# A change to a kernel

A Trainium2 kernel in Tile. Each change is traced through the code before it is run; then its result is given, and at the end why.

## The inputs

From the reference program:

~~~python
D_MODEL = 1024
BATCH = 1
SEQ = 256
DEPTH = 2
CHUNK = 64
N_A_LAYERS = DEPTH // 2
N_B_LAYERS = DEPTH - N_A_LAYERS
N_DENSE_FFN = (DEPTH + 1) // 2
N_MOE_FFN = DEPTH // 2
DEEPNORM_ALPHA = (2.0 * DEPTH) ** 0.25
DEEPNORM_BETA = (8.0 * DEPTH) ** -0.25
LN_EPS = 1e-5
RET_HEADS = 4
RET_QK_DIM = D_MODEL // RET_HEADS
RET_V_WIDTH = 2 * D_MODEL
RET_V_DIM = RET_V_WIDTH // RET_HEADS
RET_IN_WIDTH = 2 * D_MODEL + 2 * RET_V_WIDTH
ROPE_BASE = 10000.0
SB_HEADS = 16
SB_HEAD_DIM = D_MODEL // SB_HEADS
SB_QBLOCK = 128
D_FF = 2816
N_EXPERTS = 8
TOP_K = 2
D_EXPERT = 3584
D_MIX = D_MODEL
ATTN_WIDTH = D_MIX // 2
ATTN_HEAD_DIM = 64
ATTN_HEADS = ATTN_WIDTH // ATTN_HEAD_DIM
DILATED_PATTERNS = ((128, 1), (512, 4), (2048, 16))
ROPE_THETA = 10000.0
MLSTM_WIDTH = D_MIX - ATTN_WIDTH
MLSTM_HEADS = 4
MLSTM_HEAD_DIM = MLSTM_WIDTH // MLSTM_HEADS
MLSTM_CHUNK = 128
MLSTM_CONV = 5
PROJ_COLS = 3 * ATTN_WIDTH + 4 * MLSTM_WIDTH + 4 * MLSTM_HEADS
FFN_CONV = 3
def setup_inputs(seed=0):
    out = dict(first_inputs(seed))
    for name, value in second_inputs(seed + 1).items():
        if name != "x":
            out[name + "_2"] = value
    return out
def setup_inputs(seed=0):
    import zlib
    import numpy as np
    out = dict(_drawn_inputs(seed))
    spreads = {}
    factors = {'mlstm_conv_b_2': 2.986, 'mlstm_head_g_2': 2.669, 'ffn_post_g_2': 3.598}
    for name, (base, spread) in spreads.items():
        noise = np.random.default_rng([zlib.crc32(name.encode()), seed]).standard_normal(out[name].shape)
        drawn = base * np.exp(spread * noise) if base else spread * noise
        out[name] = __import__('jax').numpy.asarray(drawn.astype(out[name].dtype))
    for name, factor in factors.items():
        out[name] = (out[name] * factor).astype(out[name].dtype)
    return out
~~~

## The kernel

This version passes the check below. Parts that the changes do not touch are left out, as marked.

~~~python
import math
from contextlib import ExitStack
import numpy as np
import concourse.bass as bass
import concourse.tile as tile
from concourse import mybir
from concourse._compat import with_exitstack
F32 = mybir.dt.float32
F32R = mybir.dt.float32r
BF = mybir.dt.bfloat16
I32 = mybir.dt.int32
U32 = mybir.dt.uint32
AF = mybir.ActivationFunctionType
OP = mybir.AluOpType
PSUM = bass.MemoryType.PSUM
S, D = 256, 1024
# ... lines 17 to 22 left out
FT = 22
E = 8
SL = 7
UNIT = 2048
class Stream:
    def __init__(self, nc, pool, pairs, raws, units):
        self.nc, self.pool, self.units, self.pairs = nc, pool, units, pairs
        self.free = [(pool, "raw%d" % i, len(units)) for i in range(raws)]
# ... lines 31 to 34 left out
        self.free = slots + self.free
# ... lines 36 to 42 left out
    def load(self):
        s = self.slot()
        if s is None or self.n_load >= len(self.units):
# ... lines 46 to 51 left out
    def split_h(self):
# ... lines 53 to 56 left out
        self.nc.scalar.activation(h, self.rt[i][0], AF.Copy)
# ... lines 58 to 60 left out
    def split_l(self):
# ... lines 62 to 68 left out
        eng.tensor_tensor(l, r, h.bitcast(F32), op=OP.subtract)
# ... lines 70 to 74 left out
    def advance(self):
        while self.split_h():
            self.split_l()
        while self.split_l():
            pass
        while self.load():
            pass
# ... lines 82 to 95 left out
def half(f):
    return slice(f * 512, f * 512 + 512)
class Net:
# ... lines 99 to 107 left out
        self.ps = pool("ps", 1, space=PSUM)
        ctx.enter_context(tc.manual_schedule())
    def prepare(self, units):
        self.W = Stream(self.nc, self.ring, self.PAIRS, self.RAWS, units)
    def psA(self):
        return self.ps.tile([128, 2, 512], F32, tag="A", name="pa", bufs=2)
    def psP(self, shape, dt=F32):
        return self.ps.tile(shape, dt, tag="P", name="pp", bufs=4)
# ... lines 116 to 121 left out
    def consts(self):
# ... lines 123 to 126 left out
        self.slot = self.load(gl, a["c_slot"], [128, 128], "slot")
# ... lines 128 to 135 left out
        nc.gpsimd.tensor_tensor(self.wr[:, :, E:], wr, self.wr[:, :, :E].bitcast(F32), op=OP.subtract)
# ... lines 137 to 150 left out
    def split(self, h, l, src, eng=None):
        self.nc.scalar.activation(h, src, AF.Copy)
        (eng or self.nc.vector).tensor_tensor(l, src, h.bitcast(F32), op=OP.subtract)
# ... lines 154 to 159 left out
    def projA(self):
        h, l = self.get8()
        ps = self.psP([128, 2, S])
# ... lines 163 to 173 left out
    def projB(self):
        w = self.get8()
        ps = self.psP([128, 2, 256])
# ... lines 177 to 180 left out
    def out_unit(self, acc, w, yh, yl, u, t, first, last):
        h, l = (x.rearrange("p (k c) -> p k c", k=2) for x in w)
        s = tok(t)
        for kk in range(2):
            k = 2 * u + kk
            for i, (x, ww) in enumerate(((yh, h), (yh, l), (yl, h))):
                for f in range(2):
                    self.nc.tensor.matmul(acc[:, f, :], lhsT=x[:, k, s], rhs=ww[:, kk, half(f)],
                                          start=(first and kk == 0 and i == 0), stop=(last and kk == 1 and i == 2))
    def proj_out(self, yh, yl, n, joint):
        accs = [self.psA(), self.psA()]
        m = 4
        for u in range(n - m):
            w = self.W.get()
            for t in range(2):
                self.out_unit(accs[t], w, yh, yl, u, t, u == 0, False)
            self.W.done()
            self.W.advance()
        self.tail(accs, [(yh, yl, u) for u in range(n - m, n)], n == m, joint)
    def tail(self, accs, items, first, joint, hooks=()):
        m = len(items)
        ws = [self.W.get() for _ in range(m)]
        for i, (yh, yl, u) in enumerate(items):
            if i < len(hooks):
                hooks[i]()
            self.out_unit(accs[0], ws[i], yh, yl, u, 0, first and i == 0, i == m - 1)
        self.W.advance()
        joint.stats(0, accs[0])
        accs[1] = accs[1] or self.psA()
        for i, (yh, yl, u) in enumerate(items):
            self.out_unit(accs[1], ws[i], yh, yl, u, 1, first and i == 0, i == m - 1)
# ... lines 212 to 214 left out
            if i in (0, m - 2):
                self.W.advance()
        joint.stats(1, accs[1])
        if joint.order[-1] is not None:
            self.W.advance()
    def head(self, joint, n=4):
        ws, ps = [], []
        for i in range(n):
# ... lines 223 to 225 left out
            ps.append(self.psP([128, 2, 256]))
            self.tokB(ps[i], ws[i], 0)
        self.W.pool_of = (0, 1)
# ... lines 229 to 232 left out
    def features(self, first, n, pool):
        nc, last = self.nc, None
        def copied(ps):
            x = pool.tile([128, 2, 256], F32, tag="fl", name="fl", bufs=2)
            nc.scalar.activation(x, ps, AF.Copy)
            return x
        def flip(x):
            pt = self.psP([128, 2, S])
# ... lines 241 to 245 left out
        for ps in first:
            x = copied(ps)
            if last is not None:
# ... lines 249 to 251 left out
        ps = self.projA()
# ... lines 253 to 256 left out
    def rstd(self, var, eps, scale, n=1, tag="rs"):
        sd = self.small(n, tag + "_sd")
        self.nc.scalar.activation(sd, var, AF.Sqrt, bias=eps, scale=scale)
# ... lines 260 to 262 left out
    def start(self):
        nc, a = self.nc, self.a
        self.xh, self.xl = self.new_xT()
        W = self.W
# ... lines 267 to 269 left out
        for p in range(4):
            s = half(p)
            nc.sync.dma_start(xr[:, s], a["xT"][:, s])
            nc.sync.dma_start(t[:, s], W.units[0][:, s])
        for p in range(4):
            s = half(p)
            self.split(fh[:, s], fl[:, s], xr[:, s])
            self.split(h[:, s], l[:, s], t[:, s])
        W.ht[0] = (h, l)
        W.free += [sx, sw]
        W.n_load = W.n_h = W.n_l = 1
        W.advance()
        nc.sync.dma_start(self.new_x(), a["x"])
    def rotary(self, ps, out, cos, sin, scale, pool):
# ... lines 284 to 286 left out
        for t, cs in ((t1, cos), (t2, sin)):
            nc.vector.scalar_tensor_tensor(t, ps, scale, cs[:, None, :].to_broadcast([128, 2, S]),
                                           op0=OP.mult, op1=OP.mult)
        nc.gpsimd.tensor_tensor(out[:, 0, :], t1[:, 0, :], t2[:, 1, :], op=OP.subtract)
        nc.gpsimd.tensor_tensor(out[:, 1, :], t2[:, 0, :], t1[:, 1, :], op=OP.add)
    def retention(self):
        nc, tc, a = self.nc, self.tc, self.a
        W = self.W
        with tc.tile_pool(name="r1", bufs=1) as p, tc.tile_pool(name="r2", bufs=2) as w:
# ... lines 296 to 302 left out
            def scores(h):
                ps = self.psP([128, 384])
# ... lines 305 to 310 left out
                nc.vector.tensor_tensor(sc[:, h, :], ps, dec[:, h, :], op=OP.mult)
            on = {}
            def pv(h, t):
                ps = self.psP([128, 512])
                vs = half(h)
# ... lines 316 to 320 left out
                st = self.sm.tile([128, 6], F32, tag="st1", name="st1")
                nc.vector.bn_stats(st, ps)
                mv = self.small(2, "mv")
                nc.vector.bn_aggr(mv, st)
                r = self.rstd(mv[:, 1:2], self.eps_ln, 1.0)
                on[h, t] = w.tile([128, 512], F32, tag="wk", name="on")
                nc.vector.tensor_scalar(on[h, t], ps, mv[:, 0:1], r, op0=OP.subtract, op1=OP.mult)
            def tr(h, t):
                o = on.pop((h, t))
                ps = self.psP([128, 4, 128])
                for j in range(4):
                    nc.tensor.transpose(ps[:, j, :], o[:, tok(j)], self.ident)
                nc.scalar.activation(onT[:, 4 * h:4 * h + 4, tok(t)], ps, AF.Copy)
            for i in range(2):
                for h in range(RH):
                    ps = self.projA()
                    self.rotary(ps, qk[:, i, h], cs[:, 0, :], cs[:, 1, :], 1.0, w)
                    W.advance()
            nc.scalar.preload_act_table_set("sqrt_and_others")
            todo = []
            for h in range(RH):
                for u in range(2):
                    ps = self.projB()
                    c = h * 512 + u * 256
                    nc.scalar.activation(v[:, :, c:c + 256], ps, AF.Copy)
# ... lines 346 to 355 left out
                    W.advance()
# ... lines 357 to 360 left out
            yh = p.tile([128, 16, S], F32R, tag="b0", name="yh")
            yl = p.tile([128, 16, S], F32R, tag="b1", name="yl")
            for j in range(8):
# ... lines 364 to 369 left out
                sg = w.tile([128, 2, S], F32, tag="wk", name="sg")
                nc.scalar.activation(sg, ps, AF.Silu)
                nc.vector.tensor_tensor(sg, sg, onT[:, 2 * j:2 * j + 2, :], op=OP.mult)
                self.split(yh[:, 2 * j:2 * j + 2, :], yl[:, 2 * j:2 * j + 2, :], sg)
                W.advance()
            self.proj_out(yh, yl, 8, joint)
            return joint
    def ffn(self, joint0):
        nc, tc, W = self.nc, self.tc, self.W
        with tc.tile_pool(name="f1", bufs=1) as p, tc.tile_pool(name="f2", bufs=2) as w:
            joint = LayerNorm(self, p, w, 1)
            yh = p.tile([128, FT, S], F32R, name="yh")
            yl = p.tile([128, FT, S], F32R, name="yl")
            for j, ps in enumerate(self.features(self.head(joint0), FT, w)):
                if j == 0:
                    nc.scalar.preload_act_table_set("silu_and_others")
                sg = w.tile([128, S], F32, tag="sg", name="sg")
                nc.scalar.activation(sg, ps[:, 0, :], AF.Silu)
                nc.vector.tensor_tensor(sg, sg, ps[:, 1, :], op=OP.mult)
                self.split(yh[:, j, :], yl[:, j, :], sg)
                W.advance()
            self.proj_out(yh, yl, FT // 2, joint)
            return joint
    def stick(self, joint0):
        nc, tc, a, W = self.nc, self.tc, self.a, self.W
# ... lines 395 to 412 left out
        def z(c):
            A = self.psA()
# ... lines 415 to 422 left out
            nc.scalar.activation(e, e, AF.Exp, scale=-1.0)
            nc.scalar.activation(e, e, AF.Ln, bias=1.0)
            nc.vector.scalar_tensor_tensor(e, A[:, :, :384], 0.0, e, op0=OP.max, op1=OP.add)
            d = e.rearrange("p j (b t) -> p j b t", b=3)[:, :, 0::2, :]
            nc.gpsimd.tensor_tensor(d, d, mask[:, None, None, :].to_broadcast([128, 2, 2, 128]), op=OP.mult)
# ... lines 428 to 446 left out
        def pv(c):
            x = wt.pop(c)
            ps = self.psP([128, S])
# ... lines 450 to 458 left out
        for u in range(3):
            nc.scalar.activation(v[:, :, u * 256:u * 256 + 256], next(first), AF.Copy)
            W.advance()
        kx = w.tile([128, 2, 384], F32, tag="w", name="kx")[:, :, :256]
        nc.scalar.activation(kx, next(first), AF.Copy)
        nc.scalar.preload_act_table_set("natural_log_exp_and_others")
        for u in range(1, 8):
            W.advance()
            ps = self.projA()
            if u == 1:
                pk = self.psP([128, 2, S])
# ... lines 470 to 472 left out
                nc.scalar.activation(kT[:, :2, :], pk, AF.Copy)
            i = u // 2
            nc.scalar.activation((qT if u % 2 else kT)[:, 2 * i:2 * i + 2, :], ps, AF.Copy,
                                 scale=0.125 if u % 2 else 1.0)
# ... lines 477 to 484 left out
        W.advance()
        wv, ps = self.get8(), self.psP([128, 2, 256])
# ... lines 487 to 492 left out
        nc.scalar.activation(v[:, :, 768:], ps, AF.Copy)
# ... lines 494 to 502 left out
        self.tail([self.psA(), None], [(oh, ol, u) for u in range(4)], True, joint,
                  [lambda: None, lambda: between(7), last])
        return joint
    def open_moe(self):
        W = self.W
        self.mp = p = self.span.enter_context(self.tc.tile_pool(name="m1", bufs=1))
        self.moe_i = i = W.n_get
        end = i + 6 * E * SL
# ... lines 511 to 513 left out
    def moe(self, joint0):
        nc, tc, a, W = self.nc, self.tc, self.a, self.W
        with self.span:
            p, o = self.mp, self.shared
            end = self.moe_i + 6 * E * SL
# ... lines 519 to 537 left out
            def logits(t):
                ps = self.psP([2 * E, 128])
                self.mm3(ps, [(self.wr[:, k, :], x[:, k, tok(t)]) for k in range(KC) for x in (self.xh, self.xl)])
                nc.scalar.activation(lt[:, t, :], ps, AF.Copy)
                ps = self.psP([128, E])
                nc.tensor.matmul(ps, lhsT=lt[:, t, :], rhs=self.fold, start=True, stop=True)
                nc.scalar.activation(lg[:, t, :], ps, AF.Copy)
            def route(t):
# ... lines 546 to 550 left out
                nc.vector.tensor_tensor(sel[:, t, :], s1[:, 0, t, :], s1[:, 1, t, :], op=OP.add)
            logits(0)
            joint0.trans(1)
            for t in range(2):
                nc.scalar.activation(x3h[:, t, :], self.x[:, t, :], AF.Copy)
            nc.gpsimd.tensor_tensor(x3l[:, 0, :], self.x[:, 0, :], x3h[:, 0, :].bitcast(F32), op=OP.subtract)
# ... lines 557 to 561 left out
            nc.vector.tensor_tensor(x3l[:, 1, :], self.x[:, 1, :], x3h[:, 1, :].bitcast(F32), op=OP.subtract)
            route(1)
            ps = self.psP([128, 3, E])
# ... lines 565 to 569 left out
            nc.vector.scalar_tensor_tensor(posm, ps[:, :2, :], 1.0, sel, op0=OP.add, op1=OP.mult)
            nc.vector.tensor_scalar(posm, posm, -1.0, None, op0=OP.add)
            def onehot(dst, e, base):
                for t in range(2):
                    if base:
                        nc.vector.tensor_scalar(dst[:, t], slot, float(base), posm[:, t, e:e + 1],
                                                op0=OP.add, op1=OP.is_equal)
                    else:
                        nc.vector.tensor_scalar(dst[:, t], slot, posm[:, t, e:e + 1], None, op0=OP.is_equal)
            PM, XG = {}, {}
            def onehots(pr):
                PM[pr] = p.tile([128, 2, 2, 128], F32R, tag="PM", name="PM", bufs=2)
                for i in range(2):
                    onehot(PM[pr][:, :, i], 2 * pr + i, 0)
            onehots(0)
            nc.vector.tensor_reduce(mc, ps[:, 2, :], axis=mybir.AxisListType.X, op=OP.max)
            nc.vector.tensor_copy(mci, mc)
            def gather(dh, dl, src, n, kk):
                for x, d, eng in ((x3h, dh, 0), (x3l, dl, 1)):
                    q = self.psP([128, 2, n])
                    for j in range(2):
                        k = 2 * kk + j
                        for t in range(2):
                            nc.tensor.matmul(q[:, j, :], lhsT=x[:, t, tok(k)], rhs=src(t),
                                             start=(t == 0), stop=(t == 1))
                    if eng:
                        nc.vector.tensor_copy(d[:, 2 * kk:2 * kk + 2, :], q)
                    else:
                        nc.scalar.activation(d[:, 2 * kk:2 * kk + 2, :], q, AF.Copy)
            def gather_step(pr, kk):
                if kk == 0:
                    XG[pr] = self.new_xT() if pr % 2 else (
                        o.tile([128, KC, S], F32R, tag="kT", name="xgh"),
                        p.tile([128, KC, S], F32R, tag="xgl", name="xgl"))
                gather(XG[pr][0], XG[pr][1], lambda t: PM[pr][:, t], 256, kk)
            acc = self.x
            nc.vector.tensor_tensor(pw[:, :, 0:1], top[:, :, 1:2], top[:, :, 0:1], op=OP.subtract)
            def gates():
                nc.scalar.preload_act_table_set("exp_and_others")
                nc.scalar.activation(pw[:, :, 0:1], pw[:, :, 0:1], AF.Exp)
                nc.scalar.preload_act_table_set("silu_and_others")
                nc.vector.tensor_scalar(pw[:, :, 1:2], pw[:, :, 0:1], 1.0, None, op0=OP.add)
                nc.vector.reciprocal(pw[:, :, 2:3], pw[:, :, 1:2])
                nc.vector.tensor_tensor(pw[:, :, 3:4], pw[:, :, 0:1], pw[:, :, 2:3], op=OP.mult)
                for t in range(2):
                    nc.vector.tensor_scalar(gate[:, t, :], s1[:, 0, t, :], pw[:, t, 2:3], None, op0=OP.mult)
                    nc.vector.scalar_tensor_tensor(gate[:, t, :], s1[:, 1, t, :], pw[:, t, 3:4], gate[:, t, :],
                                                   op0=OP.mult, op1=OP.add)
                nc.gpsimd.tensor_scalar(acc, acc, ALPHA, None, op0=OP.mult)
            def slot_gate(dst, src, e):
                q = self.psP([128, 1])
                for t in range(2):
                    nc.tensor.matmul(q, lhsT=src[:, t].bitcast(F32), rhs=gate[:, t, e:e + 1],
                                     start=(t == 0), stop=(t == 1))
                nc.scalar.activation(dst, q, AF.Copy)
            def back(dst, src):
                q = self.psP([128, 2, 128])
                for t in range(2):
                    nc.tensor.transpose(q[:, t, :], src[:, t].bitcast(F32), self.ident)
                nc.scalar.activation(dst, q, AF.Copy)
            def mm_in(q, xh, xl, h, l, k0, nk=4):
                h = h.rearrange("p (k c) -> p k c", k=nk)
                l = l.rearrange("p (k c) -> p k c", k=nk)
                for kk in range(nk):
                    k = k0 + kk
                    for i, (x, ww) in enumerate(((xh, h), (xh, l), (xl, h))):
                        nc.tensor.matmul(q, lhsT=x[:, k, :], rhs=ww[:, kk, :], start=(k == 0 and i == 0),
                                         stop=(k == KC - 1 and i == 2))
            def mm_out(A, hh, hl, h, l, s, k0, nk=2):
                h = h.rearrange("p (k c) -> p k c", k=nk)
                l = l.rearrange("p (k c) -> p k c", k=nk)
                for kk in range(nk):
                    k = k0 + kk
                    for i, (x, ww) in enumerate(((hh, h), (hh, l), (hl, h))):
                        for f in range(2):
                            nc.tensor.matmul(A[:, f, :], lhsT=x[:, k, :], rhs=ww[:, kk, half(f)],
                                             start=(s == 0 and k == 0 and i == 0),
                                             stop=(s == SL - 1 and k == 3 and i == 2))
            def act(g, u, y):
                nc.scalar.activation(y, g, AF.Silu)
                nc.vector.tensor_tensor(y, y, u, op=OP.mult)
                return y
            def parts():
                return [p.tile([128, 4, 128], F32R, tag=x, name=x) for x in ("hh", "hl")]
            def turn(y, hh, hl):
                q = self.psP([128, 4, 128])
                for j in range(4):
                    nc.tensor.transpose(q[:, j, :], y[:, tok(j)], self.ident)
                self.split(hh, hl, q)
# ... lines 659 to 677 stand in the diff
                ov_w, ov_x = (x.rearrange("p k s -> p (k s)") for x in self.new_xT())
                ov_h, ov_l = ov_w[:, :D], ov_w[:, D:]
                gh, gl = (ov_x[:, i * D:i * D + D].rearrange("p (k s) -> p k s", k=KC) for i in range(2))
                P2 = p.tile([128, 2, 2, 128], F32R, tag="PM", name="P2", bufs=2)[:, :, 0]
                T2 = p.tile([128, 2, 128], F32R, tag="PT", name="T2")
                hh, hl = parts()
                A = self.psA()
                def unit(ap, i):
                    nc.sync.dma_start(ov_r, ap[:, i * D:i * D + D])
                    self.split(ov_h, ov_l, ov_r)
                    return ov_h, ov_l
                with tc.If(most > 128):
                    for e in range(E):
                        onehot(P2, e, 128)
                        back(T2, P2)
                        sg = sgate[:, E + e:E + e + 1]
                        slot_gate(sg, P2, e)
                        for kk in range(4):
                            gather(gh, gl, lambda t: P2[:, t], 128, kk)
                        for s in range(SL):
                            gu = []
                            for i in range(2):
                                q = self.psP([128, 512])
                                for j in range(4):
                                    mm_in(q, gh, gl, *unit(a["moe_w_in"][e, s, i, j // 2], j % 2), 2 * j, 2)
                                gu.append(q)
                            turn(act(*gu, ov_r[:, :512]), hh, hl)
                            for j in range(4):
                                mm_out(A, hh, hl, *unit(a["moe_w_out"][e, s, j // 2], j % 2), s, j, 1)
                        yh, yl = scaled(A, sg)
                        for t in range(2):
                            combine(T2, yh, yl, t)
            prev = part = A = None
            PT = {}
            for st in [(e, s) for e in range(E) for s in range(SL)] + [None]:
                if st is not None:
                    e, s = st
                    if st == (4, 2):
                        overflow()
                    if st == (0, 0):
                        gather_step(0, 0)
                    xh, xl = (t[:, :, tok(e % 2)] for t in XG[e // 2])
                    g = self.psP([128, 512])
                    for hf in range(2):
                        if st == (0, 0):
                            for kk in range(2 * hf + (hf == 0), 2 * hf + 2):
                                gather_step(0, kk)
                        mm_in(g, xh, xl, *W.get(), 4 * hf)
                        W.done()
                        if hf or st != (0, 0):
                            W.advance()
                if st == (0, 0):
                    gates()
                if prev is not None:
                    hh, hl = parts()
                    turn(prev[2], hh, hl)
                if part is not None and s == 1:
                    combine(*part, 0)
                if st is not None:
                    u = self.psP([128, 512])
                    for hf in range(2):
                        mm_in(u, xh, xl, *W.get(), 4 * hf)
                        W.done()
                        W.advance()
                    y = act(g, u, self.sm.tile([128, 512], F32, tag="z", name="y"))
                    if st == (E - 1, 1):
                        joint = MoeNorm(self, o, p, 3, 0)
                    if part is not None and s == 1:
                        combine(*part, 1)
                        part = None
                    if s == 2:
                        PT[e] = p.tile([128, 2, 128], F32R, tag="PT", name="PT")
                        back(PT[e], PM[e // 2][:, :, e % 2])
                        slot_gate(sgate[:, e:e + 1], PM[e // 2][:, :, e % 2], e)
                    if e % 2 == 1 and e < E - 1:
                        if s == 2:
                            onehots(e // 2 + 1)
                        elif s > 2:
                            gather_step(e // 2 + 1, s - 3)
                if prev is not None:
                    pe, psl, _ = prev
                    if psl == 0:
                        A = self.psA()
# ... lines 761 to 771 stand in the diff
            joint.trans(0)
            W.pool_of = (1, 2)
            combine(*part, 1)
            joint.stats(1, acc[:, 1, :])
            W.advance()
            return joint
    def hybrid(self, l, joint0):
        nc, tc, a, W = self.nc, self.tc, self.a, self.W
        with tc.tile_pool(name="h1", bufs=1) as p, tc.tile_pool(name="h2", bufs=2) as w:
            mix = p.tile([128, 2, 512], F32, name="mix")
            wg = mix.rearrange("p t c -> p (t c)")[:, :KC * 100].rearrange("p (k c) -> p k c", k=KC)
            nc.gpsimd.dma_start(wg, a["w_gate"][l])
            con = self.load(p, a["c_hyb"], [128, 7, 128], "con")
            bias = con[:, :4, :].rearrange("p (t s) c -> p t (s c)", t=2)
            cm, negid = con[:, 4:6, :], con[:, 6, :]
            lay = self.load(p, a["conv5"][l], [128, 49], "lay")
            cw = lay[:, :48].rearrange("p (c k) -> p c k", k=6)
            gbias = lay[:100, 48:49]
            hg = p.tile([128, 512], F32, name="hg")
            nc.gpsimd.dma_start(hg, bcast(a["head_g"][l], 512))
            cs = self.rot2
            gs = p.tile([128, 2, KC, 100], F32R, tag="at", name="gs")
            gh, gl = gs[:, 0], gs[:, 1]
            negm = p.tile([128, 2, 128], BF, name="negm")
            qk = p.tile([128, 2, 4, S], F32, tag="qk", name="qk")
            v = p.tile([128, 2, 512], F32, name="v")
            mqk = p.tile([128, 8, S], F32, tag="mqk", name="mqk")
            va = p.tile([128, 2, 4, 129], F32, tag="va", name="va")
            nc.gpsimd.memset(va[:, :, :, 128:129], 1.0)
            sg = p.tile([128, 2, 512], F32, tag="sg", name="sg")
            ya = [p.tile([128, 4, S], F32R, name=x) for x in ("yh", "yl")]
            M = p.tile([36, S], F32, name="M")
            tmp = p.tile([36, S], F32, name="tmp")
            cols = p.tile([128, 2, 2, 36], F32, name="gcols")
            li, B = (mix[:36, 0, i * S:i * S + S] for i in range(2))
            def prepare():
                self.split(gh, gl, wg)
                nc.scalar.activation(negm, cm, AF.Copy)
            def gating():
                ps = self.psP([100, S])
                self.mm3(ps, [q for k in range(KC) for q in (
                    (gh[:, k, :], self.xh[:, k, :]), (gh[:, k, :], self.xl[:, k, :]),
                    (gl[:, k, :], self.xh[:, k, :]))])
                lf = mix[64:100, 0, :S]
                lt = mix[64:100, 0, S:2 * S]
                nc.scalar.preload_act_table_set("natural_log_exp_and_others")
                nc.vector.tensor_scalar(li, ps[:36, :], gbias[:36], None, op0=OP.add)
                nc.vector.tensor_scalar(lf, ps[64:, :], gbias[64:], None, op0=OP.add)
                nc.vector.scalar_tensor_tensor(lt, lf, -1.0, lf, op0=OP.mult, op1=OP.max)
                nc.scalar.activation(lt, lt, AF.Exp, scale=-1.0)
                nc.scalar.activation(lt, lt, AF.Ln, bias=1.0)
                nc.vector.scalar_tensor_tensor(lf, lf, 0.0, lt, op0=OP.min, op1=OP.subtract)
                nc.gpsimd.memset(B, 0.0)
                nc.gpsimd.memset(M, 0.0)
                def scan(o, x, r, op):
                    nc.vector.tensor_tensor_scan(o[0:4, :], x[r:r + 4, :], x[r:r + 4, :], 0.0,
                                                 op0=op, op1=OP.bypass)
                    y = x[r + 32:r + 36, ::-1]
                    nc.vector.tensor_tensor_scan(o[32:36, ::-1], y, y, 0.0, op0=op, op1=OP.bypass)
                scan(B, mix[:, 0, :S], 64, OP.add)
                nc.vector.tensor_tensor(li, li, B, op=OP.subtract)
                scan(M, mix[:, 0, :S], 0, OP.max)
                nc.vector.tensor_tensor(tmp, B, M, op=OP.add)
                nc.scalar.activation(tmp, tmp, AF.Exp, scale=-1.0)
            def columns():
                ps = self.psP([128, 2, 2, 36])
                for i, src in enumerate((li, tmp)):
                    for t in range(2):
                        nc.tensor.transpose(ps[:, i, t, :], src[:, tok(t)], self.ident[:36, :36])
                nc.vector.tensor_copy(cols, ps)
            at = p.tile([128, 4, 2, S], F32, tag="at", name="at")
            dn = {}
            def rotated(ps):
                x = w.tile([128, 2, 4, 2, 32], F32, tag="cv", name="ro")
                t1, t2 = (w.tile([128, 2, 8, 32], F32, tag="wk", name=n) for n in ("t1", "t2"))
                for t, i in ((t1, 0), (t2, 1)):
                    nc.vector.tensor_tensor(t, ps.rearrange("p t (h d) -> p t h d", d=32),
                                            cs[:, :, i, None, :].to_broadcast([128, 2, 8, 32]), op=OP.mult)
                t1, t2 = (t.rearrange("p t (h i) d -> p t h i d", i=2) for t in (t1, t2))
                nc.vector.tensor_tensor(x[:, :, :, 0, :], t1[:, :, :, 0, :], t2[:, :, :, 1, :], op=OP.subtract)
                nc.vector.tensor_tensor(x[:, :, :, 1, :], t2[:, :, :, 0, :], t1[:, :, :, 1, :], op=OP.add)
                return x.rearrange("p t h i d -> p t (h i d)")
            def flip(dst, x, c=0, scale=1.0):
                ps = self.psP([128, 2, S])
# ... lines 856 to 860 left out
                else:
                    nc.scalar.activation(dst[0], ps, AF.Copy, scale=scale)
            def attend(n):
                A = self.psA()
# ... lines 865 to 875 left out
                if n > 0:
                    nc.scalar.activation(at[:, 2 + (n - 1) % 2], A[:, 0, :].rearrange("p (t s) -> p t s", t=2), AF.Copy)
# ... lines 878 to 881 left out
                for t in range(2):
                    nc.vector.tensor_tensor_reduce(x[:, t, :], ps[:, t, :], bias[:, t, :], 1.0, -3e38, op0=OP.add,
                                                   op1=OP.max, accum_out=m[:, t:t + 1])
                nm = self.small(2, "nm")
                nc.vector.tensor_scalar(nm, m, -1.0, None, op0=OP.mult)
# ... lines 887 to 889 left out
            def normalise(n):
# ... lines 891 to 893 left out
                nc.vector.tensor_tensor(x, x, d[:, :, None].to_broadcast([128, 2, S]), op=OP.mult)
            def pv(c):
                ps = self.psP([128, S])
# ... lines 897 to 903 left out
            def gates(h):
                A = self.psA()
# ... lines 906 to 922 left out
            def mscores(h):
                ps = self.psP([128, 2, S])
# ... lines 925 to 928 left out
                for i, c0, c1, t, s0 in ((0, 0, 256, 0, 0), (0, 256, 384, 1, 128), (1, 0, 128, 0, 0),
                                         (1, 128, 384, 1, 0)):
                    nc.vector.scalar_tensor_tensor(x[:, i, c0:c1], ps[:, t, s0:s0 + c1 - c0], k, x[:, i, c0:c1],
                                                   op0=OP.mult, op1=OP.mult)
            ssq = p.tile([128, 8], F32, name="ssq")
            def mout(h):
                x = Dt.pop(h)
                A = [self.psP([128, 2, 129]) for _ in range(2)]
# ... lines 937 to 954 left out
                for t in range(2):
                    y = mix[:, t, tok(h)]
                    nc.vector.tensor_scalar(y, o(0, t)[:, :128], r[:, 0, t:t + 1], None, op0=OP.mult)
                    nc.vector.scalar_tensor_tensor(y, o(1, t)[:, :128], r[:, 1, t:t + 1], y, op0=OP.mult, op1=OP.add)
                    j = w.tile([128, 128], BF, tag="junk1", name="junk1")
                    nc.scalar.activation(j, y, AF.Square, accum_out=ssq[:, 2 * h + t:2 * h + t + 1])
            def conv(ps, i, u):
                y = w.tile([128, 2, S], F32, tag="cv", name="cv")
                ks = [cw[:, 4 * i + 2 * u + c, :] for c in range(2)]
                for c, k in enumerate(ks):
                    nc.scalar.activation(y[:, c, :], ps[:, c, :], AF.Identity, scale=k[:, 2:3], bias=k[:, 5:6])
                return ps, y, ks, mqk[:, 4 * i + 2 * u:4 * i + 2 * u + 2, :]
            def taps(ps, y, ks, dst):
                for j, (o, s) in ((0, (slice(2, S), slice(0, S - 2))), (1, (slice(1, S), slice(0, S - 1))),
                                  (3, (slice(0, S - 1), slice(1, S))), (4, (slice(0, S - 2), slice(2, S)))):
                    for c, k in enumerate(ks):
                        nc.vector.scalar_tensor_tensor(y[:, c, o], ps[:, c, s], k[:, j:j + 1], y[:, c, o],
                                                       op0=OP.mult, op1=OP.add)
                th = w.tile([128, 2, S], F32, tag="wk", name="th")
                nc.scalar.activation(th, y, AF.Tanh, scale=0.5)
                return dst, th, y
            def silu(dst, th, y):
                nc.vector.scalar_tensor_tensor(dst, th, 1.0, y, op0=OP.add, op1=OP.mult)
# ... lines 978 to 980 left out
            def mnorm():
                nc.scalar.preload_act_table_set("sqrt_and_others")
                nc.scalar.activation(rs, ssq, AF.Sqrt, scale=4.0 / 128, bias=eps4)
                nc.vector.reciprocal(rs, rs)
            def gated(i, ps):
                c = slice(256 * i, 256 * i + 256)
                nc.scalar.activation(sg[:, :, c], ps, AF.Tanh, scale=0.5)
                nc.vector.scalar_tensor_tensor(sg[:, :, c], sg[:, :, c], 1.0,
                                               hg[:, None, c].to_broadcast([128, 2, 256]), op0=OP.add, op1=OP.mult)
            def mfinal(i):
                for h in (2 * i, 2 * i + 1):
                    for t in range(2):
                        y = mix[:, t, tok(h)]
                        nc.vector.scalar_tensor_tensor(y, y, rs[:, 2 * h + t:2 * h + t + 1], sg[:, t, tok(h)],
                                                       op0=OP.mult, op1=OP.mult)
# ... lines 996 to 1001 left out
            for u in range(14):
# ... lines 1003 to 1014 left out
                elif u in (4, 8):
                    i = u // 8
                    nc.scalar.activation(v[:, :, i * 256:i * 256 + 256], ps, AF.Copy)
                elif u in (7, 11):
                    i = u // 11
                    nc.scalar.activation(va[:, :, 2 * i:2 * i + 2, :128], ps.rearrange("p t (h d) -> p t h d", h=2),
                                         AF.Copy)
# ... lines 1022 to 1035 left out
                if u == 3:
                    W.advance()
# ... lines 1038 to 1042 left out
                if u not in (3, 13):
                    W.advance()
# ... lines 1045 to 1050 left out
            self.tail([self.psA(), self.psA()], [(*ya, 0), (*ya, 1), (*ym, 0), (*ym, 1)], True, joint,
                      [lambda: mfinal(1), lambda: normed(0), lambda: normed(1)])
            return joint
    def conv_ffn(self, l, joint0):
        nc, tc, a, W = self.nc, self.tc, self.a, self.W
        with tc.tile_pool(name="c1", bufs=1) as p, tc.tile_pool(name="c2", bufs=2) as w:
            joint = RmsNorm(self, p, w, a["ffn_post_g"][l], a["mix_pre_g"][1] if l == 0 else None)
            cw = self.load(p, a["conv3"][l], [128, 2 * FT, 4], "cw")
            yh = p.tile([128, FT, S], F32R, name="yh")
            yl = p.tile([128, FT, S], F32R, name="yl")
            for j, ps in enumerate(self.features(self.head(joint0), FT, w)):
# ... lines 1062 to 1064 left out
                for c in range(2):
                    k = cw[:, j + c * FT, :]
                    nc.scalar.activation(u[:, c, :], ps[:, c, :], AF.Identity, scale=k[:, 1:2], bias=k[:, 3:4])
                for c in range(2):
                    k = cw[:, j + c * FT, :]
                    nc.vector.scalar_tensor_tensor(u[:, c, 1:], ps[:, c, :S - 1], k[:, 0:1], u[:, c, 1:],
                                                   op0=OP.mult, op1=OP.add)
                    nc.vector.scalar_tensor_tensor(u[:, c, :S - 1], ps[:, c, 1:], k[:, 2:3], u[:, c, :S - 1],
                                                   op0=OP.mult, op1=OP.add)
# ... lines 1074 to 1076 left out
                nc.vector.tensor_tensor(u[:, 0, :], u[:, 0, :], u[:, 1, :], op=OP.mult)
                if more:
                    W.split_l()
                self.split(yh[:, j, :], yl[:, j, :], u[:, 0, :])
                W.advance()
            W.pool_of = (1, 3)
            self.proj_out(yh, yl, FT // 2, joint)
            return joint
class Joint:
# ... lines 1086 to 1093 left out
    def begin(self):
# ... lines 1095 to 1097 left out
        n.W.pool_of, n.W.order = (1, 1), [x for x in self.order if x is not None]
        self.nc.scalar.preload_act_table_set("sqrt_and_others")
        self.src = {}
    def trans(self, t):
# ... lines 1102 to 1105 left out
        for f in range(2):
            q = n.psA()[:, 0, :].rearrange("p (b c) -> p b c", b=4) if t else n.psP([128, 4, 128])
# ... lines 1108 to 1111 left out
    def flat(self, acc):
        return acc if len(acc.shape) == 2 else acc.rearrange("p a b -> p (a b)")
class LayerNorm(Joint):
# ... lines 1115 to 1117 left out
    def norm(self, z, dst, t):
        n, nc = self.n, self.nc
        mv = n.small(2, "mv")
        nc.vector.bn_aggr(mv, self.st)
        r = n.rstd(mv[:, 1:2], n.eps_ln, 1.0)
        for f in range(2):
            s = half(f)
            nc.vector.scalar_tensor_tensor(z[:, s], z[:, s], mv[:, 0:1], self.g[:, s], op0=OP.subtract, op1=OP.mult)
            nc.vector.scalar_tensor_tensor(dst[:, s], z[:, s], r, self.b[:, s], op0=OP.mult, op1=OP.add)
    def stats(self, t, acc):
# ... lines 1128 to 1130 left out
        acc = self.flat(acc)
        z = n.sm.tile([128, D], F32, tag="z", name="z")
        self.st = n.sm.tile([128, 2, 6], F32, tag="st", name="st")
        for f in range(2):
            s = half(f)
            nc.vector.scalar_tensor_tensor(z[:, s], self.xo[:, t, s], ALPHA, acc[:, s], op0=OP.mult, op1=OP.add)
            nc.vector.bn_stats(self.st[:, f, :], z[:, s])
        self.norm(z, self.xn[:, t, :], t)
        self.src[t] = self.xn[:, t, :]
class PreNorm:
    def pre(self, t):
# ... lines 1142 to 1145 left out
        for f in range(2):
            nc.scalar.activation(junk[:, half(f)], x[:, half(f)], AF.Square, accum_out=ss[:, f:f + 1])
        nc.vector.tensor_tensor(ss[:, 2:3], ss[:, 0:1], ss[:, 1:2], op=OP.add)
        r = n.rstd(ss[:, 2:3], n.eps_rms, 1.0 / D)
        z = n.sm.tile([128, D], F32, tag="z", name="z")
        for f in range(2):
            s = half(f)
            nc.vector.scalar_tensor_tensor(z[:, s], x[:, s], r, self.g2[:, s], op0=OP.mult, op1=OP.mult)
        self.src[t] = z
class MoeNorm(LayerNorm, PreNorm):
# ... lines 1156 to 1162 left out
    def stats(self, t, acc):
# ... lines 1164 to 1166 left out
        self.st = n.sm.tile([128, 2, 6], F32, tag="st", name="st")
        for f in range(2):
            nc.vector.bn_stats(self.st[:, f, :], acc[:, half(f)])
        self.norm(acc, self.xn[:, t, :], t)
        self.pre(t)
class RmsNorm(Joint, PreNorm):
    def __init__(self, net, p, w, post, pre, tag="jg"):
        super().__init__(net, p, w)
        if pre is None:
# ... lines 1176 to 1178 left out
    def stats(self, t, acc):
# ... lines 1180 to 1182 left out
        acc = self.flat(acc)
        z = n.sm.tile([128, D], F32, tag="z", name="z")
        ss = n.small(1, "ss")
        nc.scalar.activation(z, acc, AF.Square, accum_out=ss)
        r = n.rstd(ss, n.eps_rms, 1.0 / D)
        for f in range(2):
            s = half(f)
            nc.vector.scalar_tensor_tensor(z[:, s], acc[:, s], r, self.g[:, s], op0=OP.mult, op1=OP.mult)
            nc.vector.tensor_tensor(self.xn[:, t, s], z[:, s], self.xo[:, t, s], op=OP.add)
            if self.g2 is None:
                nc.sync.dma_start(n.a["out"][tok(t), s], self.xn[:, t, s])
        if self.g2 is not None:
            self.pre(t)
    def trans(self, t):
        if self.g2 is not None:
            super().trans(t)
def unit_list(a):
# ... lines 1200 to 1207 left out
    for st in [(e, s) for e in range(E) for s in range(SL)] + [None]:
        if st:
            m += [a["moe_w_in"][st[0], st[1], i, h] for i in range(2) for h in range(2)]
        if prev:
            m += [a["moe_w_out"][prev[0], prev[1], h] for h in range(2)]
        prev = st
# ... lines 1214 to 1266 left out
def layout(i):
    con = np.ascontiguousarray
    def cols(w, order=None):
        n = w.shape[1] // 128
        w = w.reshape(KC, 128, n, 128)
        if order is not None:
# ... lines 1273 to 1289 left out
    w = i["moe_w_in"][0].reshape(E, 2, 4, 128, 2, SL, 512)
    o["moe_w_in"] = con(w.transpose(0, 5, 4, 1, 3, 2, 6)).reshape(E, SL, 2, 2, 128, UNIT)
    w = i["moe_w_out"][0].reshape(E, SL, 2, 2, 128, D)
    o["moe_w_out"] = con(w.transpose(0, 1, 2, 4, 3, 5)).reshape(E, SL, 2, 128, UNIT)
# ... lines 1294 to 1330 left out
~~~

## The check

Each version is built for the chip and then run in the instruction-level simulator with its race detector on. The run must end, and the outputs must be finite and agree with the reference within bounds. A version can fail by a data race, a semaphore race, a deadlock, NaN or inf, wrong values, a read of memory that it has not written, or a refusal by the build. The simulator fills memory that was never written with NaN and refuses most reads of bytes that still belong to an earlier tile. Tile gives a tile its slot at its first write; tiles of one tag take their slots in the order in which the code first writes them, while other ready work may be reordered; a deadlock over slots is found when the kernel is built. The race detector takes semaphore waits and drains, with what follows from them, as order. Queue order serves between TensorE's matmuls and transposes, except in the row-tile case below; on another engine it does not order a compute instruction's write after an earlier compute instruction's read, whatever the distance. It also counts as data races, when nothing orders them, two engines on one PSUM bank and 32-partition quadrant, reads included; two matmuls from different row tiles of one tiling mode into one bank and quadrant; and two Pool instructions in which different Q7 cores both read or both write the same 16 partitions, the cores being counted from each operand's start partition. A wait on an engine's compute instruction covers its earlier compute instructions. Most reads of SBUF or PSUM bytes last written under another tensor's name are refused, padding included.

## Change 1, to the kernel above

~~~diff
--- before.py
+++ after.py
@@ -659,19 +659,16 @@
             def scaled(A, sg):
                 yy = p.tile([128, 2, D], F32R, tag="yy", name="yy")
                 yh, yl = yy[:, 0, :], yy[:, 1, :]
-                for f in range(2):
-                    s = half(f)
-                    nc.scalar.activation(yh[:, s], A[:, f, :], AF.Copy, scale=sg)
-                    nc.vector.scalar_tensor_tensor(yl[:, s], A[:, f, :], sg, yh[:, s].bitcast(F32),
-                                                   op0=OP.mult, op1=OP.subtract)
+                q = A.rearrange("p f c -> p (f c)")
+                nc.scalar.activation(yh, q, AF.Copy, scale=sg)
+                nc.vector.scalar_tensor_tensor(yl, q, sg, yh.bitcast(F32), op0=OP.mult, op1=OP.subtract)
                 return yh, yl
             def combine(P, yh, yl, t):
+                q = self.psA()
                 for f in range(2):
-                    q = self.psP([128, 512])
                     for i, y in enumerate((yh, yl)):
-                        nc.tensor.matmul(q, lhsT=P[:, t, :], rhs=y[:, half(f)], start=(i == 0), stop=(i == 1))
-                    o = acc[:, t, half(f)]
-                    nc.vector.tensor_tensor(o, q, o, op=OP.add)
+                        nc.tensor.matmul(q[:, f, :], lhsT=P[:, t, :], rhs=y[:, half(f)], start=(i == 0), stop=(i == 1))
+                nc.vector.tensor_tensor(acc[:, t, :], q.rearrange("p f c -> p (f c)"), acc[:, t, :], op=OP.add)
             def overflow():
                 most = nc.values_load(mci[0:1, 0:1], min_val=0, max_val=2 * S)
                 ov_r = self.sm.tile([128, D], F32, tag="z", name="ov_r")
@@ -761,11 +758,12 @@
                     for hf in range(2):
                         mm_out(A, hh, hl, *W.get(), psl, 2 * hf)
                         W.done()
-                        if hf == 0 or psl < SL - 1:
+                        if st is not None or hf == 0:
                             W.advance()
                     if psl == SL - 1:
                         part = (PT[pe],) + scaled(A, sgate[:, pe:pe + 1])
-                        W.advance()
+                        if st is None:
+                            W.advance()
                 prev = (e, s, y) if st is not None else None
             combine(*part, 0)
             joint.stats(0, acc[:, 0, :])
~~~

### Trace

1. The hunks, in order.
- `scaled`: four half-width instructions become two over 1024 columns. PSUM tile A (2 banks) is read through `q = A.rearrange("p f c -> p (f c)")`, and `yh` and `yl` are written whole.
- `combine`: `self.psP([128, 512])` (tag P, 4 slots of one bank), twice per call, becomes one `self.psA()` (tag A, 2 slots of two banks). There are four matmuls into `q[:, f, :]` and one add over 1024 columns of `acc`.
- Main loop, `W.advance()` after the `mm_out` pair: the condition becomes `st is not None or hf == 0`.
- After `scaled` in the main loop: `W.advance()` now runs only when `st is None`.

2. `scaled`, operands. A is `[128, 2, 512]` fp32, 4 KiB per partition, contiguous over two banks, so merging f and c gives one run of 1024. Is an engine read across two banks allowed? The Trainium skill's advanced engine details say that trn2 can read several PSUM banks with one instruction. `RmsNorm.stats` also reads a flattened two-bank accumulator with `nc.scalar.activation(z, acc, AF.Square, accum_out=ss)`. `yh = yy[:, 0, :]` is `[128, 1024]` in SBUF, and so is `yl`. The vector instruction has one PSUM tensor input (`q`), a pointer scalar and one SBUF tensor, so the limit of one PSUM tensor input holds.

3. `scaled`, ordering. The vector instruction reads `yh`, which the ScalarE activation writes, and both read the same banks of A. Could they overlap in a bank? The read-after-write on `yh` makes the vector instruction wait for the whole activation, so the two reads of A are apart. The last `mm_out` writes A before either, and Tile tracks that dependency. The values are those of the old halves.

4. `combine`, the numbers. Each `q[:, f, :]` is one 2 KiB bank, 512 fp32. The first matmul has `start=(i == 0)` and clears only its own bank's bits, and the second accumulates. f=0 goes to one bank and f=1 to the other, so no group clears another. The add reads `q` (PSUM) and `acc` (SBUF) and writes the same `acc` addresses element for element. The in-place update is an aligned one.

5. `W.advance()` moves. For psl 0 to 5 with a real st, the call runs after both halves, before and after the change. For psl 6 with a real st, it was hf=0 and then after `scaled`; now it is hf=0 and hf=1, both before `scaled`. For st None (psl 6), it is hf=0 and then after `scaled`, as before. The count is two in every case, and the second comes just after `W.done()`. It only puts splits and loads ahead of `scaled`; the ring tiles they touch are not those of A or `yy`. Nothing suspicious follows from the printed lines, though the body of the slot logic is left out.

6. Tag A in the main loop: does the extra use of its two slots fit? Expert 0: at st=(0,1), prev psl is 0, so `A = self.psA()` is first written there (slot a). It lives through psl 1 to 6 and is last read by `scaled` at st=(1,0). At st=(1,1), `combine(*part, 0)` takes one slot, `combine(*part, 1)` another, and then the new `A = self.psA()` follows at the end of the trip. The old A is already read out by then. The third request waits for the first combine's add, which depends on nothing later. The same holds for e=2 to 7.

7. The end of the loop. At st=None the last A is read by `scaled`. `combine(*part, 0)` takes a slot, `joint.stats(0, ...)` reads `acc`, `joint.trans(0)` uses `psP` since t is 0, and `combine(*part, 1)` takes the other slot. At most two are live, and each has a finished reader. This part closes.

8. `overflow()` also calls `combine`, and here tag A is counted again. It is called at `if st == (4, 2)`, at the head of that trip. What is live in tag A at that point?
- At st=(4,1), prev is (4,0), psl 0: `A = self.psA()` and `mm_out(A, ..., 0, 0)` write expert 4's accumulator. It is still needed: at the end of st=(4,2), with psl 1, `mm_out` accumulates into it, and so on until `scaled` at st=(5,0). One slot is held.
- In `overflow`, `A = self.psA()` stands before `with tc.If(most > 128)` and outside `for e in range(E)`. It is one tile for all eight experts. Its first write is `mm_out(A, hh, hl, ..., s, j, 1)` with e=0, s=0, and its last read is `yh, yl = scaled(A, sg)` at e=7. The second slot is held.

9. Now the first trip of that loop, e=0. Seven s steps fill overflow's A, `scaled(A, sg)` reads it, and then `for t in range(2): combine(T2, yh, yl, t)` runs. With t=0, `q = self.psA()` is a third tile of tag A, first written by `nc.tensor.matmul(q[:, f, :], ...)`. There are `bufs=2` slots. Which can be released first? Overflow's A is written again at e=1, s=0, after this combine in code order, so its release comes after e=7's `scaled`. The main A is released only after st=(5,0), which lies after the whole If block.

10. Could other ready work be reordered to free a slot? The later accesses of overflow's A are in the same block. At e=1, `onehot(P2, e, 128)` and `mm_in` could in principle proceed, but the kernel enters `tc.manual_schedule()`, and even with reordering, e=7's `scaled` leaves `yy` and needs its earlier tile free. `yy` is a single-slot tag (`p` is the bufs=1 pool `m1`), so e=1's `scaled` must wait for e=0's combine matmuls to read `yh` and `yl`. Those matmuls wait for the slot that overflow's A holds until e=7. That is a closed cycle independent of the schedule. The main A cannot help either, since work outside an If cannot be interleaved with its inside.

11. Does the run-time condition spare it? No: slots are given when the kernel is built, and the body of `with tc.If(most > 128)` is traced whatever `most` turns out to be. Before the change, the same call took tag P, where `gu`'s tiles were already read by `act`, so the overflow A and main A filled tag A exactly.

12. PSUM space does not grow: tag A 2 × 2 banks plus tag P 4 × 1 is 8 banks, as before. No space refusal comes first.

13. Weighing. The `scaled` change, the accumulate flags, the two-bank reads and the moved `W.advance()` all close. The one fault is the third live tile of tag A inside `overflow`: expert 4's accumulator and the overflow accumulator hold both slots while `combine` asks for another, and neither can be released before that combine. It is certain on every schedule and met at build, before any value is computed. The forecast is a slot deadlock.

Verdict before the run: it deadlocks (chance of passing: 4 in 100).

### Result

The version deadlocked.

~~~text
DeadlockException: Deadlock detected!
Tile pa_9047 (needed by I-9048, BassTileConditionalBlock from kernel.py::686) is waiting for a slot of tag 'A' of pool 'ps' (bufs=2); only 1 of that tag's slots is held (by pa_8989), but this control-flow block can't start until as many are free as its body uses.
If the tiles on a line above must be live at the same time, raise bufs= for their tag or give some of them another tag.
  line 1325, in kernel: with tile.TileContext(nc) as tc:
~~~

## Trying a fix

Steps 8 and 9 found it. `pa_8989` is likely expert 4's accumulator. The block at line 686, I-9048, is `tc.If`, and its body needs overflow's `A` and `combine`'s `q` together, two of `bufs=2`, while one is held. The block must need only one.

~~~diff
--- before.py
+++ after.py
@@ -664,6 +664,6 @@
                 nc.vector.scalar_tensor_tensor(yl, q, sg, yh.bitcast(F32), op0=OP.mult, op1=OP.subtract)
                 return yh, yl
-            def combine(P, yh, yl, t):
-                q = self.psA()
+            def combine(P, yh, yl, t, q=None):
+                q = q or self.psA()
                 for f in range(2):
                     for i, y in enumerate((yh, yl)):
@@ -704,5 +704,5 @@
                         yh, yl = scaled(A, sg)
                         for t in range(2):
-                            combine(T2, yh, yl, t)
+                            combine(T2, yh, yl, t, A)
             prev = part = A = None
             PT = {}
~~~

Inside the block `combine` now reuses overflow's `A`, which `scaled` has read out by then, so the body uses one slot of tag A beside expert 4's accumulator. The matmuls wait for both reads, t=1 waits for t=0's add, and the next expert starts each bank afresh. The wide add stays. The main risk is a second slot or ring fault after this block, from the moved `W.advance()`; no printed line shows one. Chance of passing: 88 in 100.

The patched version passed the check.

The patched version passed, so the block now orders; the run does not show whether `most` exceeded 128, hence whether the reused `A` was computed with, and it was not run on a chip. The patch cures the fault for the check and keeps the wide add. It gives up, inside `overflow`, the overlap of t=1's matmuls with t=0's add, which now share `A`. The moved `W.advance()` calls were not tested alone.

## Why change 1 failed

The deciding rule comes from the message: a control-flow block cannot start until as many slots are free as its body uses. Expert 4's accumulator is finished by matmuls that follow the block, so it cannot free its slot first, and a small `most` does not help, because the body is ordered at build. Before the change `combine` took tag P, so the body used one A slot and fitted beside that accumulator.

On a chip. The build stops while the instructions are being ordered, so no program exists and nothing reaches a chip.

The trace in hindsight. The forecast was right. Step 8 decided it, by counting expert 4's accumulator beside overflow's `A`, with step 9 adding `combine`'s tile as the third.

Step 8's "The second slot is held" is false for the point of failure: the message shows 1 slot held, because overflow's `A` gets its slot only inside the block, which never starts. Step 13's "hold both slots while `combine` asks for another" is false likewise: the block waits at entry for 2 slots with 1 free. Step 10's cycle, in which e=0's combine matmuls wait for a slot that overflow's `A` holds, is not the one reported either. Step 5's "the second comes just after `W.done()`" fails for st None, where `scaled` lies between.

The pass of the patched version bears out, for the simulator, that the wide reads, the accumulate flags, the place of the `W.advance()` calls and the main loop's use of tag A are sound together.

To carry over. When a helper's tile moves to a scarcer tag, check every caller. For one inside a `tc.If` block, add the slots that the body uses to those held across the block, and compare the sum with `bufs`.
